# Transformer layers with gated linear attention, MLPs and dilated grouped attention

A Trainium2 kernel in Tile, and a series of changes to it. Each change is traced through the code, then its result is given.

Each projection runs over three column chunks. `mm3` adds three float32r products of split high and low parts into a `pj` bank, and an evacuation function moves the result on. After each evacuation in `proj_n` and `accum`, `tick()` steps the generator at the head of `queue` and every generator in `lanes`, so attention work is emitted between projections. ScalarE does the exponentials, logarithms and copies, VectorE and GpSimd the elementwise work, and the four `g` banks take scores, transposes and norm sums. Tiles of one tag share a fixed number of slots, and the scheduler derives the semaphore waits between conflicting tile accesses from the order in which those accesses are emitted.

## The inputs

The reference program's inputs, by name, type and shape:

~~~text
x_prompt: float32 [1, 1024, 1024]
x_sample: float32 [8, 4, 1024]
state_hgrn: float32 [1, 8, 8, 128, 128]
cache_win1_kv: float32 [8, 128, 2, 2, 128]
cache_win2_kv: float32 [8, 512, 2, 2, 128]
cache_win3_kv: float32 [8, 2048, 2, 2, 128]
a_norm: float32 [1, 1024]
a_w_in: float32 [1, 1024, 4096]
a_lb_logits: float32 [1, 1024]
a_out_norm: float32 [1, 1024]
a_w_out: float32 [1, 1024, 1024]
kv_norm: float32 [1024]
w_kv: float32 [1024, 1536]
k_norm: float32 [3, 128]
b_norm: float32 [1, 1024]
b_w_q: float32 [1, 1024, 3072]
q_norm: float32 [1, 3, 128]
b_w_o: float32 [1, 1024, 1024]
mlp_norm: float32 [2, 1024]
mlp_w_up: float32 [2, 1024, 4096]
mlp_w_down: float32 [2, 4096, 1024]
~~~

## The kernel

This version passes the check below. Parts that the changes do not touch are left out, as marked.

~~~python
from collections import deque
from contextlib import ExitStack
import numpy as np
import concourse.bacc as bacc
import concourse.bass as bass
import concourse.tile as tile
from concourse import mybir
from concourse.bass_utils import run_bass_kernel_spmd
F32 = mybir.dt.float32
F32R = mybir.dt.float32r
U8 = mybir.dt.uint8
AF = mybir.ActivationFunctionType
ALU = mybir.AluOpType
AX = mybir.AxisListType
PSUM = bass.MemoryType.PSUM
P = 128
KD = 8
NT = 1056
NP_ = 1024
NS = 32
CW = 352
NCH = 3
CHUNKS = tuple(slice(i * CW, (i + 1) * CW) for i in range(NCH))
MLPCH = (slice(0, 384), slice(384, 768), slice(768, 1056))
PW = 384
NEED = (8, 16, 24)
EPS = 1e-6
LEVELS = (64, 32, 16, 8, 4, 2, 1)
GS = 4
DIL = (1, 4, 16)
SCALE = 128.0 ** -0.5
NEG = -1e30
WAIT = 3
SWAP = [(i + 16) % 32 for i in range(32)]
G_A, G_AO, G_M0, G_M1, G_KV, G_B = range(6)
def view(t, off, *dims):
    return bass.AP(t.tensor, t.offset + off, [t.ap[0], *([s, n] for s, n in dims)])
class Kern:
    def __init__(self, nc, tc, aps, ctx):
        self.nc, self.tc, self.a, self.ctx = nc, tc, aps, ctx
        self.const = ctx.enter_context(tc.tile_pool(name="const", bufs=1))
        self.rs = ctx.enter_context(tc.tile_pool(name="rs", bufs=2))
        self.op = [self.const.tile([P, KD, NT], F32R, name=n) for n in ("opH", "opL")]
        self.chunks = CHUNKS
        self.wp = ctx.enter_context(tc.tile_pool(name="wp", bufs=2))
        self.pp = ctx.enter_context(tc.tile_pool(name="pp", bufs=4, space=PSUM))
        self.pg = ctx.enter_context(tc.tile_pool(name="pg", bufs=4, space=PSUM))
# ... lines 48 to 56 left out
    def bank(self):
        return self.pg.tile([P, 512], F32, name="g")
    def ld(self, pool, name, shape, dt=F32):
        t = pool.tile(shape, dt, name=name)
        self.nc.sync.dma_start(t, self.a[name])
        return t
    def consts0(self):
        nc, c = self.nc, self.const
        nc.scalar.preload_act_table_set("natural_log_exp_and_others")
        self.onesD = c.tile([P, P], F32, name="onesD")
        nc.vector.memset(self.onesD, 1.0 / 1024)
        self.onesH = c.tile([P, P], F32, name="onesH")
        nc.vector.memset(self.onesH, 1.0 / 128)
        self.eps = c.tile([P, 1], F32, name="eps")
        nc.vector.memset(self.eps, EPS)
        self.gains = self.ld(c, "gains", [P, 6, KD])
    def open_res(self):
        self.rctx = ExitStack()
        p = self.rctx.enter_context(self.tc.tile_pool(name=f"res{self.wi}", bufs=1, side="right", reuse_waits="tile"))
        self.xr = p.tile([P, KD, NT], F32, name="xr")
    def close_res(self):
        self.rctx.close()
# ... lines 79 to 89 left out
        def mlp(layer):
            up = lambda g, js: q.extend((a["w_up"][layer, g * GS + j], None, False) for j in js)
            up(0, range(GS))
            for g in range(ng - 1):
                up(g + 1, (0,))
                q.extend((a["w_dn"][layer, g, i], None, False, True) for i in range(GS))
                up(g + 1, range(1, GS))
            q.extend((a["w_dn"][layer, ng - 1, i], None, i in (1, 2)) for i in range(GS))
# ... lines 98 to 105 left out
    def _prep(self, i):
        nc = self.nc
        src, gi, x, *two = self.wq[i]
        pool, s = (self.wx, "x") if x in (True, "p") else (self.wp, "")
        def pair(hi, lo, j, raw):
            nc.scalar.activation(hi[:, j:j + 4, :], raw, AF.Copy)
            nc.gpsimd.tensor_tensor(lo[:, j:j + 4, :], raw, hi[:, j:j + 4, :].bitcast(F32), op=ALU.subtract)
        with self.tc.high_priority(offset=400 if i > 1 else 0):
            if x == "q":
                hi, lo = (self.cp.tile([P, NP_], F32, name="q", bufs=6).bitcast(F32R).rearrange("p (k m) -> p k m", m=P)
                          for _ in range(2))
            else:
                hi = pool.tile([P, 8, P], F32R, name="whi" + s)
                lo = pool.tile([P, 8, P], F32R, name="wlo" + s)
            raws = []
            for j in (0, 4):
                raw = (self.wx if x is True and self.rawx else self.wp).tile([P, 4, P], F32, name="wraw")
# ... lines 123 to 128 left out
        if two:
            with self.tc.high_priority(offset=20):
                sh = self.wx.tile([P, 8, P], F32R, name="whix")
                sl = self.wx.tile([P, 8, P], F32R, name="wlox")
                (a11, a12), (a21, a22) = ((r[:, :2], r[:, 2:]) for r in raws)
                t, u = (self.wx.tile([P, 4, P], F32, name="wsum") for _ in range(2))
# ... lines 135 to 142 left out
    def wahead(self, i):
        if i < len(self.wq) and i not in self.wt and not (self.wq[i][2] == "q" and not self.merged or
                                                                (self.wq[i][2] in (True, "p") or self.wq[i][3:]) and self.wx is None):
            self._prep(i)
    def wnext(self):
        i = self.wi
        self.wi += 1
        self.wahead(i)
        self.wahead(i + 1)
        return self.wt.pop(i)
    def mm3(self, ps, w, x, ks):
        nc = self.nc
        (wh, wl), (xh, xl) = w, x
        for i, (kw, kx) in enumerate(ks):
            nc.tensor.matmul(ps, wh[:, kw, :], xh[:, kx, :], start=(i == 0), stop=False)
            nc.tensor.matmul(ps, wh[:, kw, :], xl[:, kx, :], start=False, stop=False)
            nc.tensor.matmul(ps, wl[:, kw, :], xh[:, kx, :], start=False, stop=(i == len(ks) - 1))
            if self.fine and 2 * i + 2 == len(ks):
                self.tick()
    K8 = [(k, k) for k in range(KD)]
    def proj(self, w, ops, evac):
        self.proj_n([w], ops, [evac])
    def proj_n(self, ws, ops, evacs):
        for c in range(NCH):
            for w, evac in zip(ws, evacs):
                ps = self.proj_bank(c)
                self.mm3(ps, w, ops[c], self.K8)
                evac(c, ps)
                self.tick()
    def proj_bank(self, c):
        sl = self.chunks[c]
        return self.pp.tile([P, 512], F32, name="pj")[:, :sl.stop - sl.start]
    def resid(self, m, c, ps):
        x = self.xr[:, m, self.chunks[c]]
        self.nc.vector.tensor_tensor(x, x, ps, op=ALU.add)
    def accum(self, items, ops, chunk_outer):
        todo = [(m, c) for c in range(NCH) for m in items] if chunk_outer else [(m, c) for m in items for c in range(NCH)]
        for (m, w, ks), c in todo:
            ps = self.proj_bank(c)
            self.mm3(ps, w, ops[c], ks)
            self.resid(m, c, ps)
            self.tick()
    def quarter_items(self, tiles, off):
        return [(2 * i + e, t, [(4 * e + k, off + k) for k in range(4)]) for i, t in enumerate(tiles) for e in range(2)]
    def new_ops(self, chunks):
        return [tuple(t[:, :, sl] for t in self.op) for sl in chunks]
    def split(self, c, k, ops, x, pool=False):
        nc = self.nc
        h, l = ops[c]
        nc.scalar.activation(h[:, k, :], x, AF.Copy)
        (nc.gpsimd if pool else nc.vector).tensor_tensor(l[:, k, :], x, h[:, k, :].bitcast(F32), op=ALU.subtract)
    def rstd_of(self, ms, n, rows=P):
        nc = self.nc
        r = self.rs.tile([P, 512], F32, name="rstd")[:rows, :n]
        nc.scalar.activation(r, ms, AF.Ln, bias=self.eps[:rows, 0:1])
        nc.scalar.activation(r, r, AF.Exp, scale=-0.5)
        return r
    def open_norm(self):
        self.nctx = ExitStack()
        p = self.nctx.enter_context(self.tc.tile_pool(name=f"nrm{self.wi}", bufs=6, reuse_waits="tile"))
        self.tmp = lambda n: p.tile([P, PW], F32, name="tmp")[:, :n]
        self.sq = self.tmp
        self.acc = lambda n: p.tile([P, PW], F32, name="sqacc", bufs=1)[:, :n]
    def norm(self, gi, ops, need, gaps=(3, 3, 2), hp=0, last=None):
        nc = self.nc
        steps = 0
# ... lines 209 to 237 left out
    def open_scales(self):
        self.sctx = ExitStack()
        p = self.sctx.enter_context(self.tc.tile_pool(name=f"sc{self.wi}", bufs=1, side="right", reuse_waits="tile"))
        self.scale = [p.tile([P, sl.stop - sl.start], F32, name=f"scale{c}") for c, sl in enumerate(MLPCH)]
    def norm_late(self, gi, ops, need, gaps=(3, 3, 2), hp=0):
        nc = self.nc
        steps = 0
# ... lines 245 to 271 left out
    def chunks_of(self, ops):
        return CHUNKS if ops[0][0].shape[-1] == CW else MLPCH
    def phase_a(self):
# ... lines 275 to 282 left out
        e = c.tile([P, 3, KD], F32, name="lbt")
# ... lines 284 to 292 left out
        s1 = ctx.enter_context(tc.tile_pool(name="gla1", bufs=1, reuse_waits="tile"))
        gp = self.gp = ctx.enter_context(tc.tile_pool(name="gla", bufs=2, reuse_waits="tile"))
        self.tmp = lambda n: gp.tile([P, 512], F32, name="lv", bufs=6)[:, :n]
        acc = gp.tile([P, NT], F32, name="og", bufs=1)
        accs = [acc[:, sl] for sl in CHUNKS]
        self.acc = lambda n: accs.pop()
        sqs = gp.tile([P, NT], F32, name="vT", bufs=1)
        sqs = [sqs[:, sl] for sl in CHUNKS] * KD
        self.sq = lambda n: sqs.pop()
        ops = self.new_ops(CHUNKS)
        norm = self.norm(G_A, ops, (0, 0, 0), (0, 1, 1), 150)
        next(norm)
        self.lanes.append(norm)
        self.mb = self.ld(s1, "mb", [P, 12])
        self.masks = s1.tile([P, 1920], U8, name="masks")
        self.A = s1.tile([P, 512], F32, name="A")
        nc.gpsimd.memset(self.A, 0.0)
        self.reset = self.ld(s1, "reset", [P, 480])
        self.so = s1.tile([P, 8, NS], F32, name="s_o")
        hp = lambda: tc.high_priority(offset=300)
        def ev_to(t):
            def ev(c, ps):
                with hp():
                    nc.scalar.activation(t[:, c * CW:(c + 1) * CW], ps, AF.Copy)
            return ev
        def sigmoid(x, mul):
            for c in range(NCH):
                x_ = x[:, c * CW:(c + 1) * CW]
                n = gp.tile([P, CW], F32, name="sg")
                nc.scalar.activation(n, x_, AF.Abs)
                nc.scalar.activation(n, n, AF.Exp, scale=-1.0)
                nc.scalar.activation(n, n, AF.Ln, bias=1.0)
                o = n if mul else x_
                nc.vector.scalar_tensor_tensor(o, x_, 0.0, n, op0=ALU.min, op1=ALU.subtract)
                nc.scalar.activation(o, o, AF.Exp)
                if mul:
                    nc.vector.tensor_tensor(x_, x_, n, op=ALU.mult)
        def ev_f(h, b, kt, lf):
            def ev(c, ps):
                sl = slice(c * CW, (c + 1) * CW)
                with hp():
                    f = gp.tile([P, CW], F32, name="fr")
                    nc.scalar.activation(f, ps, AF.Copy)
                n = gp.tile([P, CW], F32, name="fn", bufs=1)
                nc.scalar.activation(n, f, AF.Abs)
                nc.scalar.activation(n, n, AF.Exp, scale=-1.0)
                nc.scalar.activation(n, n, AF.Ln, bias=1.0)
                nc.vector.scalar_tensor_tensor(lf[:, sl], f, 0.0, n, op0=ALU.min, op1=ALU.subtract)
                nc.vector.scalar_tensor_tensor(n, f, 0.0, n, op0=ALU.max, op1=ALU.add)
                nc.scalar.activation(kt[:, sl], n, AF.Exp, scale=-1.0, bias=self.lnlb[:, h:h + 1])
                nc.vector.tensor_scalar(f, f, -80.0, None, op0=ALU.max)
                nc.scalar.activation(f, f, AF.Exp, scale=-1.0)
                nc.scalar.activation(f, f, AF.Ln, scale=self.lb[:, h:h + 1], bias=1.0)
                nc.vector.tensor_tensor(lf[:, sl], lf[:, sl], f, op=ALU.add)
                n, off = min(CW, NP_ - c * CW), c * CW % P
                nc.vector.tensor_tensor_scan(
                    b[:, c * CW:c * CW + n], self.reset[:, off:off + n], lf[:, c * CW:c * CW + n],
                    0.0 if c == 0 else b[:, c * CW - 1:c * CW], op0=ALU.mult, op1=ALU.add)
                if n < CW:
                    nc.vector.tensor_tensor_scan(b[:, NP_:], self.reset[:, 448:], lf[:, NP_:], 0.0, op0=ALU.mult, op1=ALU.add)
                for i in ((), (2, 3), (6, 7))[c]:
                    s = slice(i * P, i * P + P)
                    nc.vector.scalar_tensor_tensor(b[:, s], lf[:, s], b[:, s.stop - 1:s.stop], b[:, s], op0=ALU.add, op1=ALU.subtract)
            return ev
        def gate(h, og):
            self.proj(self.wnext(), ops, ev_to(og))
            sigmoid(og, False)
            nc.gpsimd.tensor_copy(self.so[:, h, :], og[:, NP_:])
        self.fine = True
        for h in range(8):
            b = gp.tile([P, NT], F32, name="b")
            kt = gp.tile([P, NT], F32, name="k")
            q = gp.tile([P, NT], F32, name="q")
            lf = gp.tile([P, NT], F32, name="lf", bufs=1)
            if h == 0:
                w = [self.wnext(), self.wnext()]
                self.proj_n(w, ops, [ev_f(h, b, kt, lf), ev_to(q)])
                for i in range(4):
                    mt = gp.tile([P, 512], F32, name="lv", bufs=6)[:, :480]
# ... lines 372 to 378 left out
            vT = gp.tile([P, NT], F32, name="vT", bufs=1)
            self.proj(self.wnext(), ops, ev_to(vT))
            if h % 4 == 0:
                new = [gp.tile([P, 4, NS], F32, name=f"s_{n}", bufs=1) for n in "bkqv"]
            for d, s in zip(new, (b, kt, q, vT)):
                nc.gpsimd.tensor_copy(d[:, h % 4, :], s[:, NP_:])
            og = gp.tile([P, NT], F32, name="og", bufs=1)
# ... lines 386 to 392 left out
        def part(hs):
            for c, sl in enumerate(MLPCH):
                if c == 2:
                    for h in hs:
                        t = self.xr[:, h, NP_:]
                        nc.vector.tensor_tensor(t, t, self.so[:, h, :], op=ALU.mult)
                for k in hs:
                    self.split(c, k, ops, self.xr[:, k, sl])
                nc.sync.dma_start(self.xr[:, hs.start:hs.stop, sl], a["xT"][:, hs.start:hs.stop, sl])
# ... lines 402 to 412 left out
        self.wx = ctx.enter_context(tc.tile_pool(name="wxA", bufs=4, reuse_waits="tile"))
# ... lines 414 to 421 left out
    def gla_levels(self, b, kt, q, levels, A):
        nc = self.nc
        nc.gpsimd.memset(A, 0.0)
        for h in levels:
            lv_t = self.gp.tile([P, P], F32, name="slv", bufs=2)[:, :]
# ... lines 427 to 440 left out
        nc.vector.copy_predicated(A, self.masks[:, 1792:], ps)
    def transp(self, dst, src, n, w=P):
        nc = self.nc
        ps = self.bank()
        for c in range(n):
            nc.tensor.transpose(ps[:w, c * P:(c + 1) * P], src[:, c * w:(c + 1) * w], self.ident)
        nc.scalar.activation(dst, ps[:w, :n * P].rearrange("p (c t) -> p c t", t=P), AF.Copy)
    def decays(self, b, kt, q):
        nc, gp = self.nc, self.gp
        r = lambda x: x.rearrange("p (c t) -> p c t", t=4)
        kd = gp.tile([P, P], F32, name="slv", bufs=2)[:, :]
# ... lines 452 to 454 left out
        qe = gp.tile([P, P], F32, name="sqe", bufs=1)
        nc.scalar.activation(qe, b, AF.Exp)
        ebl = gp.tile([P, 32], F32, name="sebl", bufs=1)
# ... lines 458 to 460 left out
    def level(self, h, b, kt, q):
        nc = self.nc
        lv = self.gp.tile([P, 512], F32, name="lv", bufs=6)[:, :]
# ... lines 464 to 470 left out
        km = self.gp.tile([P, 256], F32, name="lk", bufs=4)[:, :]
        nc.vector.tensor_tensor(view(km, 0, (h, 2), (2 * h, 128 // h), (1, h)), kv(lv), kv(kt), op=ALU.mult)
        return lv, km
    def scores(self, i, pair, A):
        nc = self.nc
        h = LEVELS[i]
        lv, km = pair
        ps = self.bank()[:, :256]
        nb = 64 // h
        for p in range(2):
            nc.tensor.matmul(view(ps, 64 * p, (128, 2), (h, nb), (1, h)),
                             km[:, P * p:P * p + P],
                             view(lv, P * p + h, (256 - h, 2), (2 * h, nb), (1, h)), start=True, stop=True)
        r = lambda t: t.rearrange("p (d n w) -> p d n w", d=2, w=h)
        nc.vector.copy_predicated(view(A, h, (256 - h, 2), (2 * h, 2 * nb), (1, h)),
                                  r(self.masks[:, 256 * i:256 * i + 256]), r(ps))
    def chunk_decays(self, b, kt, q):
        nc, gp = self.nc, self.gp
        r = lambda t: t.rearrange("p (d n w) -> p d n w", d=2, w=P)
        kd = gp.tile([P, 512], F32, name="lv", bufs=6)[:, :]
        nc.gpsimd.tensor_tensor(r(kd), view(b, P - 1, (P + 1, 2), (P, 2), (0, P)), r(b), op=ALU.subtract)
        nc.scalar.activation(kd, kd, AF.Exp)
        nc.vector.tensor_tensor(kd, kd, kt, op=ALU.mult)
        qe = gp.tile([P, 512], F32, name="lv", bufs=6)[:, :]
        nc.scalar.activation(qe, b, AF.Exp)
        ebl = gp.tile([P, 4], F32, name="ebl")
        nc.gpsimd.tensor_copy(ebl.rearrange("p (d n) -> p d n", d=2), view(qe, P - 1, (P + 1, 2), (P, 2)))
        nc.vector.tensor_tensor(qe, qe, q, op=ALU.mult)
        return kd, qe, ebl
    def gla(self, h, b, kt, q, vT, og):
        nc, gp, a = self.nc, self.gp, self.a
        if h == 0:
            yield from (None,) * 2
        vt = gp.tile([P, 8, P], F32, name="vt8", bufs=1)
        for i in range(2):
            self.transp(vt[:, 4 * i:4 * i + 4, :], vT[:, 512 * i:512 * i + 512], 4)
        made = {}
        def ahead(n):
            for i in range(max(made, default=-1) + 1, min(n + 1, 16)):
                hs = slice(i // 8 * 512, i // 8 * 512 + 512)
                x = b[:, hs], kt[:, hs], q[:, hs]
                with self.tc.high_priority(offset=50):
                    made[i] = self.level(LEVELS[i % 8], *x) if i % 8 < 7 else self.chunk_decays(*x)
        ahead(2)
        yield
        S = None
        for half in range(2):
            sl = slice(half * 512, half * 512 + 512)
            kh, qh = kt[:, sl], q[:, sl]
            A = self.A[:, :]
            ps = self.bank()
            for c in range(4):
                s = slice(c * P, (c + 1) * P)
                nc.tensor.matmul(ps[:, s], kh[:, s], qh[:, s], start=True, stop=True)
            f = lambda t: t.rearrange("p (c t) -> p c t", t=P)
            nc.vector.copy_predicated(f(A), self.masks[:, 1792:][:, None, :].to_broadcast([P, 4, P]), f(ps))
            for i in range(7):
                ahead(8 * half + i + 3)
                self.scores(i, made.pop(8 * half + i), A)
                if i < 6:
                    yield
            ahead(8 * half + 10)
            kd, qe, ebl = made.pop(8 * half + 7)
            kdT = gp.tile([P, 4, P], F32, name="kdT", bufs=1)
            with self.tc.high_priority(offset=50):
                self.transp(kdT, kd, 4)
            yield
            yield
            u = self.bank()
            for c in range(4):
                nc.tensor.matmul(u[:, c * P:(c + 1) * P], kdT[:, c, :], vt[:, 4 * half + c, :], start=True, stop=True)
            states = []
            for c in (0, 2, 1, 3):
                s = slice(c * P, (c + 1) * P)
                states.append((c, s, S))
                Sn = gp.tile([P, P], F32, name="S", bufs=5)
                with self.tc.high_priority(offset=200):
                    if S is None:
                        nc.vector.tensor_copy(Sn, u[:, s])
                    else:
                        nc.vector.scalar_tensor_tensor(Sn, S, ebl[:, c:c + 1], u[:, s], op0=ALU.mult, op1=ALU.add)
                S = Sn
            yield
            o = self.bank()
            for i, (c, s, Sp) in enumerate(states):
                nc.tensor.matmul(o[:, s], vt[:, 4 * half + c, :], A[:, s], start=i == 0, stop=False, skip_group_check=True)
            for i, (c, s, Sp) in enumerate(states):
                if Sp is not None:
# ... lines 559 to 572 left out
    def squares(self, o, n, small=False):
        nc, gp = self.nc, self.gp
        osb, sq = (gp.tile([P, P], F32, name="slv", bufs=2) for _ in range(2)) if small else (
            gp.tile([P, 4, P], F32, name="kdT", bufs=1).rearrange("p c t -> p (c t)"),
            gp.tile([P, 512], F32, name="lv", bufs=6))
        with self.tc.high_priority(offset=100):
            nc.scalar.activation(sq, o[:, :n], AF.Square)
            nc.scalar.activation(osb, o[:, :n], AF.Copy)
        return osb, sq
    def head_rstd(self, sq, n):
        ms = self.bank()[:, :n]
        self.nc.tensor.matmul(ms, self.onesH, sq, start=True, stop=True)
        return self.rstd_of(ms, n)
    def gla_sample(self, g, new):
        nc, gp, a = self.nc, self.gp, self.a
        if g == 1:
            whole = []
            for j, (n, k) in enumerate((("b", 2), ("k", 2), ("q", 2), ("lf", 1))):
                t = gp.tile([P, NT], F32, name=n, bufs=k)
# ... lines 592 to 596 left out
        vt = gp.tile([P, 1, P], F32, name="svt", bufs=1)
        self.transp(vt, vT, 1)
        A = gp.tile([P, P], F32, name="sA", bufs=1)[:, :]
# ... lines 600 to 604 left out
        kdT = gp.tile([P, 1, P], F32, name="skd", bufs=1)
        self.transp(kdT, kd, 1)
        ot = gp.tile([P, P], F32, name="ot", bufs=1)
        yield
        for i in range(4):
            vm = gp.tile([P, 2, P], F32, name="vm", bufs=1)
# ... lines 611 to 613 left out
            for j in range(0, 4, 2):
                if g == 0:
                    st = [gp.tile([P, 2, P], F32, name="st", bufs=2) for _ in range(2)]
# ... lines 617 to 627 left out
                for x in range(2):
                    km = gp.tile([P, P], F32, name="km")
# ... lines 630 to 658 left out
    def mlp(self, layer, ops, after=None):
        nc, tc = self.nc, self.tc
        NG = 32 // GS
        ctx = ExitStack()
        self.wx = ctx.enter_context(tc.tile_pool(name=f"wxm{layer}", bufs=2, reuse_waits="tile"))
        hpool = self.hp = ctx.enter_context(tc.tile_pool(name=f"mlp{layer}", bufs=2, reuse_waits="tile"))
        def split(dst, x, pool=False):
            hi, lo = dst
            nc.scalar.activation(hi, x, AF.Copy)
            (nc.gpsimd if pool else nc.vector).tensor_tensor(lo, x, hi.bitcast(F32), op=ALU.subtract)
# ... lines 669 to 699 left out
        def hidden(g):
            last = g == NG - 1
            early = (0, 2) if last else (0, 3)
            two = lambda shape, name, bufs: [hpool.tile(shape, F32R, name=name + x, bufs=bufs) for x in "HL"]
# ... lines 704 to 707 left out
            for n, k in enumerate(early):
                hb[0][k] = cut(b, n)
            def rest():
                a, b, c = two([P, 3, 288], "h", 1), two([P, 5, PW], "hq", 1), two([P, 7, PW], "hb", 1)
                hs.update((k, cut(a, k - 1)) for k in range(1, 4))
                hb[0].update((k, cut(b, n)) for n, k in enumerate(k for k in range(7) if k not in early))
                hb[1].update((k, cut(c, k)) for k in range(7))
            return hs, hb, rest
        def ups(g, js):
            hs, hb, rest, evs = made[g]
            for j in js:
                if j == 1:
                    rest()
                self.proj(self.wnext(), ops, evs[j])
# ... lines 722 to 748 left out
    def mmx(self, ps, items, start=True, stop=True):
        nc = self.nc
        for i, ((wh, wl), kw, (xh, xl)) in enumerate(items):
            nc.tensor.matmul(ps, wh[:, kw, :], xh, start=start and i == 0, stop=False, skip_group_check=True)
            nc.tensor.matmul(ps, wh[:, kw, :], xl, start=False, stop=False, skip_group_check=True)
            nc.tensor.matmul(ps, wl[:, kw, :], xh, start=False, stop=stop and i == len(items) - 1, skip_group_check=True)
    def down(self, m, ws, hs, hb):
        w, s = ws
        x = lambda i, c: self.xr[:, m + i, self.chunks[c]]
        def prod(ps, w, kw, b, start=False, stop=False):
            self.mmx(ps, [(w, kw + i, hb[i][b]) for i in range(2)], start, stop)
        def add(i, c, ps):
            with self.tc.high_priority(offset=30):
                self.nc.vector.tensor_tensor(x(i, c), x(i, c), ps, op=ALU.add)
        def alone(i):
            ps = self.bank()[:, :288]
            self.mmx(ps, [(w, 4 * i + k, hs[k]) for k in range(4)])
            self.resid(m + i, 2, ps)
        A, B = (self.pp.tile([P, 512], F32, name="pj")[:, :PW] for _ in range(2))
        C = self.bank()[:, :PW]
# ... lines 769 to 784 left out
    def tick(self):
        for _ in range(2 if self.every and self.ticks % self.every == 0 else 1):
            while self.queue and next(self.queue[0], "end") == "end":
                self.queue.popleft()
        self.ticks += 1
        for lane in list(self.lanes):
            if next(lane, "end") == "end":
                self.lanes.remove(lane)
    def drain(self):
        while self.queue or self.lanes:
            self.tick()
    def phase_c(self, ops):
# ... lines 797 to 805 left out
        cp = self.cp = cxa.enter_context(tc.tile_pool(name="att", bufs=2, reuse_waits="tile"))
        cb = self.cb = cxb.enter_context(tc.tile_pool(name="prj", bufs=1, side="right", reuse_waits="tile"))
        self.cos = self.ld(cb, "cos", [32, NT])
        self.sin = self.ld(cb, "sin", [32, NT])
        one = lambda n, s: cp.tile(s, F32, name=n, bufs=1)
# ... lines 811 to 830 left out
        for c, sl in enumerate(MLPCH):
            for i in range(2):
                t = cp.tile([P, 768], F32, name="mu", bufs=1)[:, :2 * (sl.stop - sl.start)].rearrange("p (h t) -> p h t", h=2)
# ... lines 834 to 837 left out
        def tail():
            yield from att
            yield from self.merge(1, self.to_ops)
# ... lines 841 to 844 left out
        self.acc = lambda n: cp.tile([P, 512], F32, name="us")[:, :n]
        self.sq = self.tmp = lambda n: cp.tile([P, 512], F32, name="pt", bufs=4)[:, :n]
# ... lines 847 to 866 left out
    def half_o(self, ops, off):
        for i in range(4):
            w = self.wnext()
            self.accum([(2 * i + e, w, [(4 * e + k, off + k) for k in range(4)]) for e in range(2)], ops, i == 0)
    def nat(self, t, g, lo, hi):
        d = DIL[g]
        if d == 1:
            return t[:, lo:hi]
        return t.rearrange("p (a l) -> p l a", a=d)[:, lo // d:hi // d, :]
    def nat_in(self, t, g):
        d = DIL[g]
        return t if d == 1 else t.rearrange("p (l a) -> p l a", a=d)
    def rot(self, t, g):
        nc = self.nc
        d = DIL[g]
        for lo in (0, 512):
# ... lines 883 to 887 left out
            else:
                a0, da = lo * d // NP_, d // 2
                x = t[:32, lo:lo + 512]
                tab = lambda y: y[:, :NP_].rearrange("p (l a) -> p a l", a=d)[:, a0:a0 + da, :]
                cs, sn = tab(self.cos), tab(self.sin)
                f = lambda y: y.rearrange("p (a l) -> p a l", a=da)
            self.rot_on(x, f, cs, sn, 512)
    def rot_on(self, x, f, cs, sn, n):
        nc = self.nc
        sw = self.cb.tile([32, 512], F32, name="rsw", bufs=2)[:, :n]
        nc.vector.stream_shuffle(sw, x, SWAP)
        nc.gpsimd.tensor_tensor(f(x), f(x), cs, op=ALU.mult)
        nc.vector.tensor_tensor(f(sw), f(sw), sn, op=ALU.mult)
        nc.vector.tensor_tensor(x, x, sw, op=ALU.add)
    def unit(self, kv, g, ops, first):
        nc, tc, cp, cb, a = self.nc, self.tc, self.cp, self.cb, self.a
        hp = lambda: tc.high_priority(offset=300)
        kt = cp.tile([P, NP_], F32, name="kt")
        vT = cb.tile([P, NP_], F32, name="vT")
        su = cp.tile([P, 5, NS], F32, name="su")
        sv = cp.tile([P, NS], F32, name="sv")
        def span(c):
            lo, hi = c * CW, min(NP_, (c + 1) * CW)
            return lo, hi, hi - lo
        def ev_k(c, ps):
            lo, hi, n = span(c)
            raw = ps
            sq = cb.tile([P, CW], F32, name="hsq")
            nc.scalar.activation(sq, raw, AF.Square)
            ms = self.bank()[:, :CW]
            nc.tensor.matmul(ms, self.onesH, sq, start=True, stop=True)
            r = self.rstd_of(ms, CW)
            gain = self.hg[:, g:g + 1]
            nc.vector.scalar_tensor_tensor(self.nat(kt, g, lo, hi), self.nat_in(raw[:, :n], g), gain,
                                           self.nat_in(r[:, :n], g), op0=ALU.mult, op1=ALU.mult)
            if n < CW:
                nc.vector.scalar_tensor_tensor(su[:, 0, :], raw[:, n:], gain, r[:, n:], op0=ALU.mult, op1=ALU.mult)
        def ev_v(c, ps):
            lo, hi, n = span(c)
            with hp():
                nc.scalar.activation(self.nat(vT, g, lo, hi), self.nat_in(ps[:, :n], g), AF.Copy)
                if n < CW:
                    nc.scalar.activation(sv, ps[:, n:], AF.Copy)
        if first:
            w = [self.wnext(), self.wnext()]
# ... lines 933 to 936 left out
        self.rot(kt, g)
        nc.sync.dma_start(a["k_p"][kv, g], kt)
        nc.sync.dma_start(a["v_p"][kv, g], vT)
        gain = self.hg[:, 3 + g:4 + g]
        rq = cp.tile([P, 8, 4], F32, name="rq")
        qs = []
        def columns(p, R):
            yield from (None,) * 2
            ps = self.bank()
            for j in range(8):
                nc.tensor.transpose(ps[:, j * 64:(j + 1) * 64], R[:, j * P:(j + 1) * P], self.ident[:64, :64])
            nc.vector.tensor_scalar(rq[:, :, 2 * p:2 * p + 2], ps.rearrange("p (j r x) -> p j r x", r=2, x=32)[:, :, :, 0],
                                    SCALE, None, op0=ALU.mult)
        for p in range(2):
            sqs = [cb.tile([P, 2, CW], F32, name=f"sq{c}") for c in range(NCH)]
            for e in range(2):
                q = cp.tile([P, NP_], F32, name="q", bufs=6)
                def ev_q(c, ps):
                    lo, hi, n = span(c)
                    with hp():
                        nc.scalar.activation(self.nat(q, g, lo, hi), self.nat_in(ps[:, :n], g), AF.Copy, scale=gain)
                        nc.scalar.activation(sqs[c][:, e, :n], ps[:, :n], AF.Square)
                        if n < CW:
                            nc.scalar.activation(su[:, 1 + 2 * p + e, :], ps[:, n:], AF.Copy)
                self.proj(self.wnext(), ops, ev_q)
                self.rot(q, g)
                qs.append(q)
            R = cb.tile([64, NP_], F32, name="R")
            mss = [self.bank() for _ in range(NCH)]
            for c in range(NCH):
                lo, hi, n = span(c)
                for e in range(2):
                    o = 32 * (2 * (c % 2) + e)
                    nc.tensor.matmul(mss[c][o:o + 32, :n], self.onesH[:, :32], sqs[c][:, e, :n],
                                     start=True, stop=True, tile_position=(0, o))
            for c in range(NCH):
                lo, hi, n = span(c)
                rows = slice(64 * (c % 2), 64 * (c % 2) + 64)
                r = self.rs.tile([P, 512], F32, name="rstd")[rows, :n]
                nc.scalar.activation(r, mss[c][rows, :n], AF.Ln, bias=self.eps[rows, 0:1])
                nc.scalar.activation(self.nat(R, g, lo, hi), self.nat_in(r, g), AF.Exp, scale=-0.5)
            self.lanes.insert(0, columns(p, R))
        sq = cp.tile([P, 4 * NS], F32, name="ssq", bufs=1)
        qf = su[:, 1:5, :].rearrange("p r t -> p (r t)")
        nc.scalar.activation(sq, qf, AF.Square)
        ms = self.bank()[:, :P]
        nc.tensor.matmul(ms, self.onesH, sq, start=True, stop=True)
        rr = self.rstd_of(ms, P)
        nc.vector.scalar_tensor_tensor(qf, qf, gain, rr, op0=ALU.mult, op1=ALU.mult)
        f = lambda y: y.rearrange("p (h t) -> p h t", t=NS)
        bc = lambda y: y[:, NP_:][:, None, :].to_broadcast([32, 5, NS])
        self.rot_on(su[:32].rearrange("p h t -> p (h t)"), f, bc(self.cos), bc(self.sin), 5 * NS)
        nc.sync.dma_start(a["k_s"][kv, g], su[:, 0, :])
        nc.sync.dma_start(a["v_s"][kv, g], sv)
        return self.attend(kv, g, qs, kt, vT, rq, su, sv)
    def attend(self, kv, g, qs, kt, vT, rq, su, sv):
        cp = self.cp
        vt = cp.tile([P, 8, P], F32, name="vt", bufs=1)
        for i in range(2):
            self.transp(vt[:, 4 * i:4 * i + 4, :], vT[:, 512 * i:512 * i + 512], 4)
        yield from (None,) * WAIT
        md = cp.tile([P, 8, 4, 2], F32, name="md")
        pr = pt = None
        smp = self.samp(kv, g, su, sv)
        for j in range(10):
            nxt = self.att1(g, j, qs, kt, rq, md) if j < 8 else None
            if pt is not None:
                self.att3(kv, g, j - 2, pt, vt)
            if j >= 8:
                next(smp)
            pt = self.att2(g, j - 1, pr) if pr is not None else None
            pr = nxt
            yield
        self.md_out(kv, g, md)
        yield from smp
    def window(self, g, j):
        if g == 2:
            return [j], self.band3
        if (g == 0 and j == 0) or (g == 1 and j % 2 == 0):
            return [j], self.band[:, P:]
        return [j - 1, j], self.band
    def att1(self, g, j, qs, kt, rq, md):
# ... lines 1019 to 1022 left out
        pr = cp.tile([P, 4, 256], F32, name="pr", bufs=2)
        nm = cp.tile([P, 4], F32, name="nm", bufs=3)
# ... lines 1025 to 1037 left out
    def att2(self, g, j, pr):
        nc, cp = self.nc, self.cp
        pts = []
        for i in range(len(self.window(g, j)[0])):
# ... lines 1042 to 1044 left out
            pt = cp.tile([P, 512], F32, name="pt", bufs=4)
# ... lines 1046 to 1048 left out
    def att3(self, kv, g, j, pts, vt):
# ... lines 1050 to 1056 left out
        us = cp.tile([P, 512], F32, name="us")
# ... lines 1058 to 1066 left out
    def md_out(self, kv, g, md):
# ... lines 1068 to 1070 left out
        if g == 0:
            nc.sync.dma_start(d.rearrange("(j p) x -> p j x", p=P), f)
        elif g == 1:
            d = d.rearrange("(n p a) x -> n p a x", n=2, a=4)
            f = f.rearrange("p (a n) x -> p n a x", n=2)
            for n in range(2):
                nc.sync.dma_start(d[n], f[:, n])
        else:
            d = d.rearrange("(l j e) x -> e l j x", e=2, j=8)
            for e in range(2):
                nc.sync.dma_start(d[e], f[64 * e:64 * e + 64])
    def samp(self, kv, g, su, sv):
        nc, cp, a = self.nc, self.cp, self.a
        n = P if g == 0 else 512
        mask = self.smk[min(g, 1)]
        for e in range(2):
            nc.vector.tensor_copy(self.z[e][:, :, 16 * e:16 * e + 16].rearrange("p b (t r) -> p b t r", r=4),
                                  su[:, 1:5, :].rearrange("p r (b e t) -> p e b t r", e=2, t=4)[:, e])
        load = lambda src: (lambda t: (nc.sync.dma_start(t, src), t)[1])(
            cp.tile([P, 2048], F32, name="cc", bufs=1)[:, :src.shape[1]])
        vs = cp.tile([NS, P], F32, name="vs")
        ck = load(a[f"ck{g}"][kv, 0])
        yield
        ps = self.bank()
        nc.tensor.transpose(ps[:NS, :P], sv, self.ident)
        nc.scalar.activation(vs, ps[:NS, :P], AF.Copy)
        yield
        ps = self.bank()
        for e in range(2):
            for b in range(4):
                nc.tensor.matmul(ps[32 * b:32 * b + 32, :n], self.z[e][:, b, :], ck[:, b * n:b * n + n],
                                 start=(e == 0), stop=(e == 1), tile_position=(0, 32 * b))
            ck = load(a[f"ck{g}"][kv, 1] if e == 0 else a[f"cv{g}"][kv, 0])
            yield from (None,) * (2 if e == 0 else 1)
        pn = self.bank()[:, :NS]
        for e in range(2):
            nc.tensor.matmul(pn, self.z[e].rearrange("p b x -> p (b x)"), su[:, 0, :], start=(e == 0), stop=(e == 1))
        S = cp.tile([P, 4, 256], F32, name="pr", bufs=2).rearrange("p a b -> p (a b)")
        m = cp.tile([P, 4], F32, name="sm")
# ... lines 1110 to 1112 left out
        else:
            f, mk, mn = (lambda t: t.rearrange("p (a i) -> p a i", a=4)), mask[:, 0:4][:, :, None].to_broadcast([P, 4, P]), mask[:, 4:]
        nc.vector.tensor_tensor_reduce(f(S[:, :n]), f(ps[:, :n]), mk, SCALE, -3.0e38, ALU.add, ALU.max, m[:, 0:1])
        nc.vector.tensor_tensor_reduce(S[:, n:n + NS], pn, mn, SCALE, -3.0e38, ALU.add, ALU.max, m[:, 1:2])
        nc.vector.tensor_tensor(uo[:, P:P + 1], m[:, 0:1], m[:, 1:2], op=ALU.max)
        nc.vector.tensor_scalar(m[:, 2:3], uo[:, P:P + 1], -1.0, None, op0=ALU.mult)
        nc.scalar.activation(S[:, :n + NS], S[:, :n + NS], AF.Exp, bias=m[:, 2:3], accum_out=uo[:, P + 1:P + 2])
        yield
        pt, pn = (cp.tile([P, 512], F32, name="pt", bufs=4).rearrange("p (k x) -> p k x", x=P) for _ in range(2))
        nk = n // P
        self.transp(pt[:, 0:nk, :], S[:, :n], nk)
        self.transp(pn[:NS, 0:1, :], S[:, n:n + NS], 1, w=NS)
        u = self.bank()
        for k in range(nk):
            if k == 2:
                ck = load(a[f"cv{g}"][kv, 1])
                yield from (None,) * 2
            for b in range(4):
                o = 1024 * (k % 2) + 256 * b
                nc.tensor.matmul(u[32 * b:32 * b + 32, :256], pt[:, k, 32 * b:32 * b + 32], ck[:, o:o + 256],
                                 start=(k == 0), stop=(k == nk - 1), tile_position=(0, 32 * b))
        nc.tensor.matmul(u[:, 256:384], pn[:NS, 0, :], vs, start=True, stop=True)
        nc.vector.tensor_scalar(uo[:, :P], u[:, :P], self.rowm[:, 0:1], None, op0=ALU.mult)
        nc.vector.scalar_tensor_tensor(uo[:, :P], u[:, P:256], self.rowm[:, 1:2], uo[:, :P], op0=ALU.mult, op1=ALU.add)
        nc.vector.tensor_tensor(uo[:, :P], uo[:, :P], u[:, 256:384], op=ALU.add)
    def coeffs(self, c, m, den, n):
        nc = self.nc
        M, D = c[:, 3, 0], c[:, 3, 1]
        nc.vector.tensor_tensor(M, m[:, 0], m[:, 1], op=ALU.max)
        nc.vector.tensor_tensor(M, M, m[:, 2], op=ALU.max)
        nc.vector.tensor_tensor(c[:, 0], m, M[:, None, :].to_broadcast([P, 3, n]), op=ALU.subtract)
        nc.scalar.activation(c[:, 0], c[:, 0], AF.Exp)
        nc.vector.tensor_tensor(c[:, 1], c[:, 0], den, op=ALU.mult)
        nc.vector.tensor_tensor(D, c[:, 1, 0], c[:, 1, 1], op=ALU.add)
        nc.vector.tensor_tensor(D, D, c[:, 1, 2], op=ALU.add)
        nc.vector.reciprocal(D, D)
        nc.vector.tensor_tensor(c[:, 2], c[:, 0], D[:, None, :].to_broadcast([P, 3, n]), op=ALU.mult)
    def merge(self, kv, put):
        nc, cp, a = self.nc, self.cp, self.a
        m = cp.tile([P, 3, 8, 8], F32, name="mmd", bufs=1)
        for g in range(3):
            nc.sync.dma_start(m[:, g], a["mdt"][kv, g].rearrange("(n p) r s -> p n (r s)", p=P))
        mv = m.rearrange("p g n (r s) -> p s g (n r)", s=2)
        c = cp.tile([P, 4, 3, 32], F32, name="mc", bufs=1)
        self.coeffs(c, mv[:, 0], mv[:, 1], 32)
        cf = c[:, 2].rearrange("p g (n r) -> p g n r", r=4)
        cs = cp.tile([P, 4, 3, 1], F32, name="mcs", bufs=1)
        us = self.uo[kv][:, :, None, :]
        self.coeffs(cs, us[:, :, :, P], us[:, :, :, P + 1], 1)
        def load(n, half):
            u = (cp.tile([P, 768], F32, name="mu", bufs=1) if kv == 0 else
                 cp.tile([P, NP_], F32, name="kt")[:, :768])
            nc.sync.dma_start(u.rearrange("p (g x) -> p g x", g=3),
                              a["ub"][kv, :, n * P:(n + 1) * P, 2 * half:2 * half + 2].rearrange("g t r d -> t g (r d)"))
            return u.rearrange("p (g r d) -> p g r d", g=3, r=2)
# ... lines 1168 to 1170 left out
        for i, (n, half) in enumerate(items + [(8, 0)]):
# ... lines 1172 to 1174 left out
            R = 2 if n < 8 else 1
            o = cp.tile([P, 2, P], F32, name="mo")
# ... lines 1177 to 1192 left out
    def to_dram(self, src, h, lo):
        _, k, n = src.shape
        t = self.cp.tile([P, 2, P], F32, name="om", bufs=1).rearrange("p a b -> p (a b)")[:, :k * n].rearrange("p (h t) -> p h t", h=k)
        self.nc.scalar.activation(t, src, AF.Copy)
        self.nc.sync.dma_start(self.a["oT"][:, h:h + k, lo:lo + n], t)
    def to_ops(self, src, h, lo):
        _, k, n = src.shape
        dH, dL = (t[:, 4 + h:4 + h + k, lo:lo + n] for t in self.op)
        self.nc.scalar.activation(dH, src, AF.Copy)
        self.nc.vector.tensor_tensor(dL, src, dH.bitcast(F32), op=ALU.subtract)
def trace(nc, tc, aps, stage=99):
    def dbg():
        k.drain()
        k.nctx.close()
        nc.sync.dma_start(aps["dbg"], k.xr)
        k.close_res()
# ... lines 1209 to 1234 left out
def pack_w(w):
    K, N = w.shape
    return np.ascontiguousarray(w.reshape(K // P, P, N // P, P).transpose(2, 1, 0, 3))
def pack_q(w):
    return np.ascontiguousarray(w.reshape(4, P, 4, 2, P).transpose(2, 1, 3, 0, 4).reshape(4, P, 8, P))
def pack_two(w):
    return np.ascontiguousarray(w.reshape(2, 2, P, 4, 2, P).transpose(3, 2, 4, 1, 0, 5).reshape(4, P, 8, P))
def pack_g(g):
    return np.ascontiguousarray(g.reshape(-1, P).T)
# ... lines 1244 to 1316 left out
OUTS = {"st_p": (8, P, P), "st_s": (8, P, 8, P), "k_p": (2, 3, P, NP_), "v_p": (2, 3, P, NP_),
# ... lines 1318 to 1331 left out
def kernel(**inputs):
# ... lines 1333 to 1335 left out
    for n, v in d.items():
        aps[n] = nc.dram_tensor(n, v.shape, mybir.dt.from_np(v.dtype), kind="ExternalInput").ap()
    for n, shape in OUTS.items():
        aps[n] = nc.dram_tensor(n, shape, F32, kind="ExternalOutput").ap()
# ... lines 1340 to 1344 left out
~~~

## The check

Each version is built for the chip and then run in the instruction-level simulator with its race detector on. The run must end, and the outputs must be finite and agree with the reference within bounds. A version can fail by a data race (a PSUM bank conflict among them), a semaphore race, a deadlock, NaN or inf, wrong values, a read of memory that it has not written, or a refusal by the build. The simulator fills memory that was never written with NaN and refuses most reads of bytes that still belong to an earlier tile. Tile gives a tile its slot at its first write; tiles of one tag take their slots in the order in which the code first writes them, while other ready work may be reordered; a deadlock over slots is found when the kernel is built.

## Change 1, to the kernel above

This one passes the check and is taken as given; some later changes start from it.

~~~diff
--- before.py
+++ after.py
@@ -499,8 +499,6 @@
         return kd, qe, ebl
     def gla(self, h, b, kt, q, vT, og):
         nc, gp, a = self.nc, self.gp, self.a
-        if h == 0:
-            yield from (None,) * 2
         vt = gp.tile([P, 8, P], F32, name="vt8", bufs=1)
         for i in range(2):
             self.transp(vt[:, 4 * i:4 * i + 4, :], vT[:, 512 * i:512 * i + 512], 4)
~~~

## Change 2, to the kernel above

This one passes the check and is taken as given; a later change starts from it.

~~~diff
--- before.py
+++ after.py
@@ -912,16 +912,20 @@
         def ev_k(c, ps):
             lo, hi, n = span(c)
             raw = ps
-            sq = cb.tile([P, CW], F32, name="hsq")
-            nc.scalar.activation(sq, raw, AF.Square)
-            ms = self.bank()[:, :CW]
-            nc.tensor.matmul(ms, self.onesH, sq, start=True, stop=True)
-            r = self.rstd_of(ms, CW)
-            gain = self.hg[:, g:g + 1]
-            nc.vector.scalar_tensor_tensor(self.nat(kt, g, lo, hi), self.nat_in(raw[:, :n], g), gain,
-                                           self.nat_in(r[:, :n], g), op0=ALU.mult, op1=ALU.mult)
-            if n < CW:
-                nc.vector.scalar_tensor_tensor(su[:, 0, :], raw[:, n:], gain, r[:, n:], op0=ALU.mult, op1=ALU.mult)
+            sq = cb.tile([P, CW], F32, name="hsq", bufs=2)
+            with hp():
+                nc.scalar.activation(sq, raw, AF.Square)
+            def rest():
+                yield
+                ms = self.bank()[:, :CW]
+                nc.tensor.matmul(ms, self.onesH, sq, start=True, stop=True)
+                r = self.rstd_of(ms, CW)
+                gain = self.hg[:, g:g + 1]
+                nc.vector.scalar_tensor_tensor(self.nat(kt, g, lo, hi), self.nat_in(raw[:, :n], g), gain,
+                                               self.nat_in(r[:, :n], g), op0=ALU.mult, op1=ALU.mult)
+                if n < CW:
+                    nc.vector.scalar_tensor_tensor(su[:, 0, :], raw[:, n:], gain, r[:, n:], op0=ALU.mult, op1=ALU.mult)
+            self.lanes.insert(0, rest())
         def ev_v(c, ps):
             lo, hi, n = span(c)
             with hp():
@@ -976,18 +980,22 @@
                 nc.scalar.activation(r, mss[c][rows, :n], AF.Ln, bias=self.eps[rows, 0:1])
                 nc.scalar.activation(self.nat(R, g, lo, hi), self.nat_in(r, g), AF.Exp, scale=-0.5)
             self.lanes.insert(0, columns(p, R))
-        sq = cp.tile([P, 4 * NS], F32, name="ssq", bufs=1)
-        qf = su[:, 1:5, :].rearrange("p r t -> p (r t)")
-        nc.scalar.activation(sq, qf, AF.Square)
-        ms = self.bank()[:, :P]
-        nc.tensor.matmul(ms, self.onesH, sq, start=True, stop=True)
-        rr = self.rstd_of(ms, P)
-        nc.vector.scalar_tensor_tensor(qf, qf, gain, rr, op0=ALU.mult, op1=ALU.mult)
-        f = lambda y: y.rearrange("p (h t) -> p h t", t=NS)
-        bc = lambda y: y[:, NP_:][:, None, :].to_broadcast([32, 5, NS])
-        self.rot_on(su[:32].rearrange("p h t -> p (h t)"), f, bc(self.cos), bc(self.sin), 5 * NS)
-        nc.sync.dma_start(a["k_s"][kv, g], su[:, 0, :])
-        nc.sync.dma_start(a["v_s"][kv, g], sv)
+        def fresh():
+            sq = cp.tile([P, 4 * NS], F32, name="ssq", bufs=1)
+            qf = su[:, 1:5, :].rearrange("p r t -> p (r t)")
+            nc.scalar.activation(sq, qf, AF.Square)
+            yield
+            yield
+            ms = self.bank()[:, :P]
+            nc.tensor.matmul(ms, self.onesH, sq, start=True, stop=True)
+            rr = self.rstd_of(ms, P)
+            nc.vector.scalar_tensor_tensor(qf, qf, gain, rr, op0=ALU.mult, op1=ALU.mult)
+            f = lambda y: y.rearrange("p (h t) -> p h t", t=NS)
+            bc = lambda y: y[:, NP_:][:, None, :].to_broadcast([32, 5, NS])
+            self.rot_on(su[:32].rearrange("p h t -> p (h t)"), f, bc(self.cos), bc(self.sin), 5 * NS)
+            nc.sync.dma_start(a["k_s"][kv, g], su[:, 0, :])
+            nc.sync.dma_start(a["v_s"][kv, g], sv)
+        self.lanes.insert(0, fresh())
         return self.attend(kv, g, qs, kt, vT, rq, su, sv)
     def attend(self, kv, g, qs, kt, vT, rq, su, sv):
         cp = self.cp
@@ -1087,9 +1095,9 @@
             nc.vector.tensor_copy(self.z[e][:, :, 16 * e:16 * e + 16].rearrange("p b (t r) -> p b t r", r=4),
                                   su[:, 1:5, :].rearrange("p r (b e t) -> p e b t r", e=2, t=4)[:, e])
         load = lambda src: (lambda t: (nc.sync.dma_start(t, src), t)[1])(
-            cp.tile([P, 2048], F32, name="cc", bufs=1)[:, :src.shape[1]])
+            cp.tile([P, 2048], F32, name="cc")[:, :src.shape[1]])
         vs = cp.tile([NS, P], F32, name="vs")
-        ck = load(a[f"ck{g}"][kv, 0])
+        cc = [load(a[f"ck{g}"][kv, e]) for e in range(2)]
         yield
         ps = self.bank()
         nc.tensor.transpose(ps[:NS, :P], sv, self.ident)
@@ -1098,10 +1106,11 @@
         ps = self.bank()
         for e in range(2):
             for b in range(4):
-                nc.tensor.matmul(ps[32 * b:32 * b + 32, :n], self.z[e][:, b, :], ck[:, b * n:b * n + n],
+                nc.tensor.matmul(ps[32 * b:32 * b + 32, :n], self.z[e][:, b, :], cc[e][:, b * n:b * n + n],
                                  start=(e == 0), stop=(e == 1), tile_position=(0, 32 * b))
-            ck = load(a[f"ck{g}"][kv, 1] if e == 0 else a[f"cv{g}"][kv, 0])
-            yield from (None,) * (2 if e == 0 else 1)
+            if e == 0 or g:
+                cc.append(load(a[f"cv{g}"][kv, e]))
+            yield
         pn = self.bank()[:, :NS]
         for e in range(2):
             nc.tensor.matmul(pn, self.z[e].rearrange("p b x -> p (b x)"), su[:, 0, :], start=(e == 0), stop=(e == 1))
@@ -1117,19 +1126,16 @@
         nc.vector.tensor_tensor(uo[:, P:P + 1], m[:, 0:1], m[:, 1:2], op=ALU.max)
         nc.vector.tensor_scalar(m[:, 2:3], uo[:, P:P + 1], -1.0, None, op0=ALU.mult)
         nc.scalar.activation(S[:, :n + NS], S[:, :n + NS], AF.Exp, bias=m[:, 2:3], accum_out=uo[:, P + 1:P + 2])
-        yield
+        yield from (None,) * 4
         pt, pn = (cp.tile([P, 512], F32, name="pt", bufs=4).rearrange("p (k x) -> p k x", x=P) for _ in range(2))
         nk = n // P
         self.transp(pt[:, 0:nk, :], S[:, :n], nk)
         self.transp(pn[:NS, 0:1, :], S[:, n:n + NS], 1, w=NS)
         u = self.bank()
         for k in range(nk):
-            if k == 2:
-                ck = load(a[f"cv{g}"][kv, 1])
-                yield from (None,) * 2
             for b in range(4):
                 o = 1024 * (k % 2) + 256 * b
-                nc.tensor.matmul(u[32 * b:32 * b + 32, :256], pt[:, k, 32 * b:32 * b + 32], ck[:, o:o + 256],
+                nc.tensor.matmul(u[32 * b:32 * b + 32, :256], pt[:, k, 32 * b:32 * b + 32], cc[2 + k // 2][:, o:o + 256],
                                  start=(k == 0), stop=(k == nk - 1), tile_position=(0, 32 * b))
         nc.tensor.matmul(u[:, 256:384], pn[:NS, 0, :], vs, start=True, stop=True)
         nc.vector.tensor_scalar(uo[:, :P], u[:, :P], self.rowm[:, 0:1], None, op0=ALU.mult)
~~~

## Change 3, on top of change 2

~~~diff
--- before.py
+++ after.py
@@ -912,20 +912,16 @@
         def ev_k(c, ps):
             lo, hi, n = span(c)
             raw = ps
-            sq = cb.tile([P, CW], F32, name="hsq", bufs=2)
-            with hp():
-                nc.scalar.activation(sq, raw, AF.Square)
-            def rest():
-                yield
-                ms = self.bank()[:, :CW]
-                nc.tensor.matmul(ms, self.onesH, sq, start=True, stop=True)
-                r = self.rstd_of(ms, CW)
-                gain = self.hg[:, g:g + 1]
-                nc.vector.scalar_tensor_tensor(self.nat(kt, g, lo, hi), self.nat_in(raw[:, :n], g), gain,
-                                               self.nat_in(r[:, :n], g), op0=ALU.mult, op1=ALU.mult)
-                if n < CW:
-                    nc.vector.scalar_tensor_tensor(su[:, 0, :], raw[:, n:], gain, r[:, n:], op0=ALU.mult, op1=ALU.mult)
-            self.lanes.insert(0, rest())
+            sq = cb.tile([P, CW], F32, name="hsq")
+            nc.scalar.activation(sq, raw, AF.Square)
+            ms = self.bank()[:, :CW]
+            nc.tensor.matmul(ms, self.onesH, sq, start=True, stop=True)
+            r = self.rstd_of(ms, CW)
+            gain = self.hg[:, g:g + 1]
+            nc.vector.scalar_tensor_tensor(self.nat(kt, g, lo, hi), self.nat_in(raw[:, :n], g), gain,
+                                           self.nat_in(r[:, :n], g), op0=ALU.mult, op1=ALU.mult)
+            if n < CW:
+                nc.vector.scalar_tensor_tensor(su[:, 0, :], raw[:, n:], gain, r[:, n:], op0=ALU.mult, op1=ALU.mult)
         def ev_v(c, ps):
             lo, hi, n = span(c)
             with hp():
~~~

The change returns the K normalisation in `ev_k` to inline code with `hsq` at the pool's default of one buffer, while `fresh()` and the two-buffer `cc` stay. Two things are to be checked: whether the single `hsq` slot and the `g` banks are released in write order across chunks and running lanes, and whether `su[:, 0, :]` is written before `fresh()` rotates and stores it.

The ScalarE `Square` writes `hsq`, and its one reader, the matmul into `ms`, follows in the same `ev_k` call with no tick between. For the slot, the next chunk's `Square` waits on that earlier matmul. `ms` is read by the `Ln` in `rstd_of`, again in that call. `fresh()` and `columns` call `self.bank()` after their two yields and read the bank in the same step, so neither holds one while it is pending. `samp` keeps one bank, `ps`, across yields. With `ms` that makes two of four; with the three `mss` it makes four. No slot waits for a reader emitted after the claimant.

Chunk 2 spans columns 704 to 1024, so `n` is 320, below 352, and `ev_k` itself writes `su[:, 0, :]`. `fresh()` enters `lanes` after the twelve `ev_q` evacuations, and rotates and stores in its third step. `samp` copies `su` at `j` = 8, the twelfth step of `attend`. At no more than two steps a tick that is tick six or later, while `fresh()` ends at tick three.

Verdict: it passes the check.

Result: the version passed the check.

## Change 4, on top of change 1

~~~diff
--- before.py
+++ after.py
@@ -523,15 +523,14 @@
             f = lambda t: t.rearrange("p (c t) -> p c t", t=P)
             nc.vector.copy_predicated(f(A), self.masks[:, 1792:][:, None, :].to_broadcast([P, 4, P]), f(ps))
             for i in range(7):
-                ahead(8 * half + i + 3)
+                ahead(8 * half + i + 2)
                 self.scores(i, made.pop(8 * half + i), A)
                 if i < 6:
                     yield
-            ahead(8 * half + 10)
+            ahead(8 * half + 9)
             kd, qe, ebl = made.pop(8 * half + 7)
             kdT = gp.tile([P, 4, P], F32, name="kdT", bufs=1)
-            with self.tc.high_priority(offset=50):
-                self.transp(kdT, kd, 4)
+            self.transp(kdT, kd, 4)
             yield
             yield
             u = self.bank()
~~~

The change shortens the lookahead in `gla` by one entry and emits the `kdT` transposes at ordinary priority. Two things are to be checked: whether the `lv`, `lk` and `kdT` slots are released in an order that the later first writes can wait for, and whether `made` holds each key when it is popped and never empties early enough for `max(made, default=-1)` to restart.

At score stage `i` the entries alive are `i`, `i + 1` and `i + 2`. Entry 7 comes from `chunk_decays` and takes two `lv` tiles, so their peak is four of six `lv` slots and three of four `lk`. Around the end of the first half the `lv` first writes run 5, 6, `kd`, `qe`, 8, 9, then `sq` and 10. `sq` and 10 can take the slots of 5 and 6, whose readers in `scores` are emitted earlier; entry 11 can take that of `kd`, whose transposes are emitted earlier too. In the single `kdT` slot the four `u` matmuls read `kdT` before `osb` claims it. Losing the priority moves no first write of that tag past another.

`ahead(2)` leaves keys 0 to 2. Stage 5 adds 7, stage 6 adds 8, and `ahead(9)` adds 9, so popping 7 leaves 8 and 9. In the second half stage 5 adds 15; later calls give `range(16, 16)`. `made` empties only at `made.pop(15)`, after the last `ahead`, so `default=-1` serves the first call alone.

Verdict: it passes the check.

Result: the version passed the check.

## Change 5, on top of change 1

~~~diff
--- before.py
+++ after.py
@@ -319,8 +319,8 @@
             for c in range(NCH):
                 x_ = x[:, c * CW:(c + 1) * CW]
                 n = gp.tile([P, CW], F32, name="sg")
-                nc.scalar.activation(n, x_, AF.Abs)
-                nc.scalar.activation(n, n, AF.Exp, scale=-1.0)
+                nc.vector.scalar_tensor_tensor(n, x_, -1.0, x_, op0=ALU.mult, op1=ALU.min)
+                nc.scalar.activation(n, n, AF.Exp)
                 nc.scalar.activation(n, n, AF.Ln, bias=1.0)
                 o = n if mul else x_
                 nc.vector.scalar_tensor_tensor(o, x_, 0.0, n, op0=ALU.min, op1=ALU.subtract)
@@ -334,8 +334,8 @@
                     f = gp.tile([P, CW], F32, name="fr")
                     nc.scalar.activation(f, ps, AF.Copy)
                 n = gp.tile([P, CW], F32, name="fn", bufs=1)
-                nc.scalar.activation(n, f, AF.Abs)
-                nc.scalar.activation(n, n, AF.Exp, scale=-1.0)
+                nc.vector.scalar_tensor_tensor(n, f, -1.0, f, op0=ALU.mult, op1=ALU.min)
+                nc.scalar.activation(n, n, AF.Exp)
                 nc.scalar.activation(n, n, AF.Ln, bias=1.0)
                 nc.vector.scalar_tensor_tensor(lf[:, sl], f, 0.0, n, op0=ALU.min, op1=ALU.subtract)
                 nc.vector.scalar_tensor_tensor(n, f, 0.0, n, op0=ALU.max, op1=ALU.add)
~~~

The change replaces the ScalarE `Abs` in `sigmoid` and `ev_f` with a VectorE `scalar_tensor_tensor` and drops `scale=-1.0` from the following `Exp`. Two things are to be checked: whether the `sg` and `fn` slots, now first written by VectorE, are released without a circular wait between VectorE and ScalarE, and whether the new operand order leaves minus the absolute value in `n` for `Exp`.

Tag `sg` has the pool's two slots and `fn` has one. For each chunk the order is the new VectorE write of `n`, the ScalarE `Exp` and `Ln`, then the VectorE `min`/`subtract`. In `sigmoid` the last access of `n` is that VectorE op, or the closing `mult` when `mul` is set; in `ev_f` it is the ScalarE `Exp` into `kt`. A slot is released only after all accessors of its tile, and they are all emitted before the next claimant in code order. The chain VectorE, ScalarE, VectorE needs nothing from a later chunk, so the later first write waits backward and no circle forms.

The op computes `x_` times −1, then the minimum with `x_`: 3 gives −3 and −2 gives −2, which is minus the absolute value. Multiplying by −1 is exact. The Trainium skill, "ScalarE: Activation LUTs", gives an activation as `func(scale * in + bias)`, so `Exp` without a scale receives the argument it had from `Abs` with `scale=-1.0`. `Ln` with `bias=1.0` and the lines after it see the same `n`.

Verdict: it passes the check.

Result: the version passed the check.
